# A change to a kernel

A Trainium2 kernel in Tile for eight cores. Each change is traced through the code before it is run; then its result is given, and at the end why.

## The inputs

From the reference program:

~~~python
D_MODEL = 1024
BATCH = 1
SEQ = 1024
DEPTH = 2
N_MIXERS = 2
PLE_DIM = 256
FFN_HIDDEN = ((8 * D_MODEL // 3 + 255) // 256) * 256
DA_HEADS = 8
DA_HEAD_DIM = D_MODEL // (2 * DA_HEADS)
Q_BLOCK = 128
NA_HEADS = 16
NA_HEAD_DIM = D_MODEL // NA_HEADS
GRID_W = 64
NA_KR = 8
NA_KC = 16
NORM_EPS = 1e-6
SUBLN_EPS = 1e-5
kernel_name = "hybrid_diffattn_natten_encoder"
_drawn_inputs = setup_float32
def setup_float32(seed: int = 0) -> dict:
    key = jax.random.key(0)
    ks = jax.random.split(key, 24)
    n_a = (DEPTH + 1) // 2
    n_b = DEPTH // 2
    D, F = D_MODEL, FFN_HIDDEN
    f32 = jnp.float32
    def nrm(k, shape, scale):
        return jax.random.normal(k, shape, f32) * scale
    return {
        "x": nrm(ks[0], (BATCH, SEQ, D), 1.0),
        "p": nrm(ks[1], (DEPTH, BATCH, SEQ, PLE_DIM), 1.0),
        "norm_mix": 1.0 + nrm(ks[2], (DEPTH, D), 0.05),
        "norm_ffn": 1.0 + nrm(ks[3], (DEPTH, D), 0.05),
        "norm_ple": 1.0 + nrm(ks[4], (DEPTH, D), 0.05),
        "norm_final": 1.0 + nrm(ks[5], (D,), 0.05),
        "da_w_qkv": nrm(ks[6], (n_a, D, 3 * D), D ** -0.5),
        "da_w_o": nrm(ks[7], (n_a, D, D), D ** -0.5),
        "da_lambda_q1": nrm(ks[8], (n_a, DA_HEAD_DIM), 0.1),
        "da_lambda_k1": nrm(ks[9], (n_a, DA_HEAD_DIM), 0.1),
        "da_lambda_q2": nrm(ks[10], (n_a, DA_HEAD_DIM), 0.1),
        "da_lambda_k2": nrm(ks[11], (n_a, DA_HEAD_DIM), 0.1),
        "da_subln": 1.0 + nrm(ks[12], (n_a, 2 * DA_HEAD_DIM), 0.05),
        "na_w_qkv": nrm(ks[13], (n_b, D, 3 * D), D ** -0.5),
        "na_b_qkv": nrm(ks[14], (n_b, 3 * D), 0.02),
        "na_rpb": nrm(ks[15], (n_b, NA_HEADS, 2 * NA_KR - 1, 2 * NA_KC - 1), 0.5),
        "na_w_o": nrm(ks[16], (n_b, D, D), D ** -0.5),
        "ffn_w_gate": nrm(ks[17], (DEPTH, D, F), D ** -0.5),
        "ffn_w_up": nrm(ks[18], (DEPTH, D, F), D ** -0.5),
        "ffn_w_down": nrm(ks[19], (DEPTH, F, D), F ** -0.5),
        "ple_w_proj": nrm(ks[20], (DEPTH, PLE_DIM, D), PLE_DIM ** -0.5),
        "ple_w_gate": nrm(ks[21], (DEPTH, D, D), D ** -0.5),
    }
def setup_float32(seed=0):
    import zlib
    import numpy as np
    out = dict(_drawn_inputs(seed))
    spreads = {}
    factors = {'norm_ple': 6.074, 'da_lambda_k1': 8.0, 'da_lambda_q2': 8.0, 'na_b_qkv': 4.336}
    for name, (base, spread) in spreads.items():
        noise = np.random.default_rng([zlib.crc32(name.encode()), seed]).standard_normal(out[name].shape)
        drawn = base * np.exp(spread * noise) if base else spread * noise
        out[name] = __import__('jax').numpy.asarray(drawn.astype(out[name].dtype))
    for name, factor in factors.items():
        out[name] = (out[name] * factor).astype(out[name].dtype)
    return out
def setup_inputs():
    return {k: jnp.asarray(v).astype(jnp.bfloat16) for k, v in setup_float32(0).items()}
~~~

## The kernel

This version passes the check below. Parts that the changes do not touch are left out, as marked.

~~~python
import math
from contextlib import ExitStack
import numpy as np
import ml_dtypes
import concourse.bass as bass
from concourse import mybir
from concourse.libnrt import PhysicalAddress, get_dma_mask_from_physical, logical_to_physical_core_id
BF = mybir.dt.bfloat16
F32 = mybir.dt.float32
AF = mybir.ActivationFunctionType
ALU = mybir.AluOpType
AX = mybir.AxisListType
ALL8 = ("core_a", "core_b", "hbm")
GROUPS = [list(range(8))]
D = 1024
FF = 2816
def input_shard_spec():
    return {
        "x": (None, ALL8, None),
        "p": (None, None, ALL8, None),
        "na_rpb": (None, ALL8, None, None),
    }
def _consts():
# ... lines 24 to 34 left out
    for c in range(8):
        s8 = 8.0 * 2.0 ** (-(c + 1))
        left = np.stack([-s8 * one, -s8 * one, s8 * hi, s8 * lo])
        kpos[c, 0] = 1.0
        kpos[c, 1:, 0] = left[:, None, :]
        kpos[c, 1:, 1] = -left[:, None, :]
        corr[c] = -2.0 * s8 * np.maximum(d[None, :] - d[:, None], 0)
    cols = np.arange(64)
    cs = np.clip(cols - 8, 0, 48)
    ok = (cols[None, :] >= cs[:, None]) & (cols[None, :] < cs[:, None] + 16)
    mask = np.where(ok, 0.0, -1e30).astype(np.float32)
    mask = np.concatenate([mask[::-1], mask[::-1]], 0)
# ... lines 47 to 52 left out
def kernel(tc, ins, outs):
# ... lines 54 to 61 left out
    rpb_pad = nc.dram_tensor("rpb_pad", [30, 128], BF)
    lam_init = 0.8 - 0.6 * math.exp(0.0)
    V, S, G, T, Y = nc.vector, nc.scalar, nc.gpsimd, nc.tensor, nc.sync
    x = ins["x"]
    PSUM = bass.MemoryType.PSUM
    es = ExitStack()
    ET = mybir.EngineType
    ORD = {ET.PE, ET.Activation, ET.DVE, ET.Pool, ET.SP}
    const = es.enter_context(tc.tile_pool(name="const", bufs=1))
    wpool = es.enter_context(tc.tile_pool(name="w", bufs=13))
    acts = es.enter_context(tc.tile_pool(name="acts", bufs=1))
    idf = const.tile([128, 2, 128], BF, name="idf")
    ident, flip = idf[:, 0, :], idf[:, 1, :]
    gnat = [const.tile([n, 128], BF, name=f"gnat{n}") for n in (16, 32)]
    gT = const.tile([128, 3, 2, 8], F32, name="gT")
    neghalf = const.tile([128, 2], F32, name="neghalf")
    idones = const.tile([128, 2, 128], F32, name="idones")
    G.memset(idones[:, 1, :], 1.0)
    G.memset(neghalf[:], -0.5)
    neglam = const.tile([128, 1], F32, name="neglam")
    subl = const.tile([128, 1], F32, name="subl")
    h = acts.tile([128, D], F32, name="h")
    hb = acts.tile([128, D], BF, name="hb")
    hT = acts.tile([128, 8, 128], BF, name="hT")
    xown = acts.tile([128, D], BF, name="xown")
    pps = acts.tile([128, 2, 256], BF, name="pps")
    pT = acts.tile([128, 2, 2, 128], BF, name="pT")
    pp = acts.tile([128, 2, D], BF, name="pp")
    recv = acts.tile([128, 8, 128], BF, name="recv")
    send = acts.tile([128, 8, 128], BF, name="send")
    recv2 = acts.tile([128, 8, 128], BF, name="recv2")
    send2 = acts.tile([128, 8, 128], BF, name="send2")
    aT = acts.tile([128, 22, 128], BF, name="aT")
    gfin = acts.tile([128, D], BF, name="gfin")
    wq1 = acts.tile([128, 8, 3, 128], BF, name="wq1")
    bias = acts.tile([128, 15, 64], BF, name="bias")
    bq = acts.tile([128, 3], F32, name="bq")
    bvr = acts.tile([128, 128], BF, name="bvr")
    def std(src2d):
        nk = src2d.shape[0] // 128
        def load(gate):
            t = wpool.tile([128, nk, 1024], BF, name="wt", tag="w")
            if gate is not None:
                G.tensor_copy(t[0:1, 0, 0:1], gate)
            Y.dma_start(out=t[:], in_=src2d.rearrange("(k p) c -> p k c", p=128))
            return t
        return load
    late = []
    def gu_load(layer, c):
        gsrc = ins["ffn_w_gate"][layer].rearrange("(k p) f -> p k f", p=128)
        usrc = ins["ffn_w_up"][layer].rearrange("(k p) f -> p k f", p=128)
        def load(gate):
            t = wpool.tile([128, 8, 512], BF, name="gu", tag="w")
            if gate is not None:
                G.tensor_copy(t[0:1, 0, 0:1], gate)
                G.tensor_copy(t[0:1, 0, 256:257], gate)
            Y.dma_start(out=t[:, :, 0:256], in_=gsrc[:, :, c * 256:(c + 1) * 256])
            def up(gate=None):
                if gate is not None:
                    G.tensor_copy(t[0:1, 0, 256:257], gate)
                Y.dma_start(out=t[:, :, 256:512], in_=usrc[:, :, c * 256:(c + 1) * 256])
            if (layer, c) in ((0, 6), (1, 7)):
                late.append(up)
            else:
                up()
            return t
        return load
    def wp_load(gate):
        t = wpool.tile([128, 2, 2, 1024], BF, name="wpt", tag="w")
        Y.dma_start(out=t[:], in_=ins["ple_w_proj"].rearrange("l (k p) c -> p l k c", p=128))
        return t
    plan = [wp_load]
    for layer in range(2):
        w_o = ins["da_w_o"][0] if layer == 0 else ins["na_w_o"][0]
        plan += [std(w_o[i * 512:(i + 1) * 512, :]) for i in range(2)]
        plan += [gu_load(layer, c) for c in range(11)]
        plan += [std(ins["ffn_w_down"][layer, i * 512:min(i * 512 + 512, FF), :]) for i in range(6)]
        plan += [std(ins["ple_w_gate"][layer, i * 512:(i + 1) * 512, :]) for i in range(2)]
    issued = []
    def issue_to(n, gate=None):
        while len(issued) < n:
            issued.append(plan[len(issued)](gate))
            gate = None
    def weight(i):
        issue_to(i + 1)
        return issued[i]
    def rstd(pool, ss, n, eps, tag):
        r = pool.tile([128, n], F32, name=f"rs_{tag}")
        ms = pool.tile([128, n], F32, name=f"ms_{tag}")
        G.tensor_scalar(ms[:], ss, eps, None, ALU.add)
        G.tensor_tensor(r[:], ms[:], neghalf[:, 0:n], ALU.pow)
        return r
    PIECES = [(0, 1), (1, 2), (2, 4), (4, 6), (6, 8)]
    A2A = "R P S F -> S P R F"
    def opened(dsts, n):
        stack = ExitStack()
        cc = stack.enter_context(tc.collective(replica_groups=GROUPS, shared_outs=[d[:] for d in dsts], sems=n))
        return cc, stack
    def alltoall(cc, stack, dst, src):
        cc.remote_dma_broadcast_einops(dst[:], src[:], remote_sem=cc.sems[0], rearrange=A2A)
        cc.wait_inc(cc.sems[0], 16, acquire=[dst[:]])
        stack.close()
    def at(tiles, k, pieces=None):
        for (a, b), t in zip(pieces or PIECES, tiles):
            if k < b:
                return t[:, :, k - a, :]
    def fold(w, a0, a1, layer, ks=range(8), eng=None):
        for k in ks:
            w2 = w[:, k, a0:a1, :].rearrange("p a c -> p (a c)")
            (eng or V).tensor_scalar(w2, w2, gT[:, 0, layer, k:k + 1], None, ALU.mult)
    with tc.tile_pool(name="l0", bufs=1) as l0, \
         tc.tile_pool(name="ps0", bufs=2, space=PSUM) as ps0:
        Q = l0.tile([128, 2, 1024], BF, name="Q")
        K = l0.tile([128, 2, 2, 1024], BF, name="K")
        Vt = l0.tile([128, 8, 132], BF, name="Vt")
        corr = l0.tile([128, 128], BF, name="corr")
        negm = l0.tile([128, 2, 2, 2, 66], BF, name="negm")
        G.memset(negm[:], 0.0)
        mx = l0.tile([128, 8, 2, 2], F32, name="mx")
        def unit_a(j, i):
# ... lines 182 to 184 left out
            if j == 0 and i % 3 == 2:
                sa = ps0.tile([128, 512], F32, name="sa", tag="tp", bufs=1)
            else:
                sa = ps0.tile([128, 512], F32, name="sa", tag="sa")
# ... lines 189 to 199 left out
        def row_max(j):
            V.tensor_reduce(negm[:, j % 2, :, :, 64], mx[:, 2 * j:2 * j + 2], AX.X, ALU.max, negate=True)
        def finish_a(j):
            pm = ps0.tile([128, 2, 2, 128], F32, name="pm", tag="tp", bufs=1)
            for m in range(2):
                for q2 in range(2):
                    T.matmul(pm[0:66, m, q2, :], negm[:, j % 2, q2, m, :], ident, start=True, stop=True)
            S.copy(Q[64:65, :, j * 256:(j + 1) * 256], pm[64:65].rearrange("p m a b -> p m (a b)"))
        with tc.tile_pool(name="l0a", bufs=1) as l0a:
            wq = l0a.tile([128, 8, 3, 128], BF, name="wq")
            xA = [l0a.tile([128, 8, b - a, 128], BF, name=f"xA{a}") for a, b in PIECES]
            xn = l0a.tile([128, D], BF, name="xn")
            ss = l0a.tile([128, 2], F32, name="ss")
            sub_row = l0.tile([1, 128], BF, name="sub_row")
            lam4 = l0.tile([128, 4, 64], BF, name="lam4")
            brow = l0.tile([3, 128], BF, name="brow")
            msk = l0.tile([128, 64], BF, name="msk")
            rp = l0.tile([30, 128], BF, name="rp")
            tab = l0.tile([128, 15, 64], BF, name="tab")
            wsrc = ins["da_w_qkv"][0].rearrange("(k p) c -> p k c", p=128)
            def ld_wq(j):
                q, me = (S, pid_s) if j < 2 else (Y, pid)
                q.dma_start(out=wq[:, :, j, :], in_=wsrc[:, :, bass.ds(me * 128 + j * 1024, 128)])
            with tc.manual_schedule(engines=ORD):
                cc, stack = opened(xA, 5)
                wz = l0a.tile([128, 512], BF, name="wz")
                V.memset(wz[:], 0.0)
                wm = ps0.tile([128, 512], F32, name="wm", tag="sb", bufs=3)
                def warm_x(n, w=512):
                    for i in range(n):
                        T.matmul(wm[:, 0:w], wz[:, 0:128], wz[:, 0:w], start=True, stop=True)
# ... lines 231 to 239 left out
                pid = nc.sync.partition_id()
                S.activation(xn[:, 0:512], xown[:, 0:512], AF.Square, scale=1.0 / 32, accum_out=ss[:, 0:1])
                V.scalar_tensor_tensor(xn[:, 512:1024], xown[:, 512:1024], 1.0 / 1024, xown[:, 512:1024], ALU.mult, ALU.mult,
                                       accum_out=ss[:, 1:2])
                ms = l0a.tile([128, 1], F32, name="msx")
                V.tensor_scalar(ms[:], ss[:, 1:2], ss[:, 0:1], 1e-6, ALU.add, ALU.add)
                rsx = l0a.tile([128, 1], F32, name="rsx")
                G.tensor_tensor(rsx[:], ms[:], neghalf[:, 0:1], ALU.pow)
                tpg = ps0.tile([128, 16], BF, name="tpg", tag="tp", bufs=1)
                T.transpose(tpg[:], gnat[0][:], ident[0:16, 0:16])
# ... lines 250 to 252 left out
                for i, (a, b) in enumerate(PIECES):
                    cs = slice(a * 128, b * 128)
                    V.tensor_scalar(xn[:, cs], xown[:, cs], rsx[:], None, ALU.mult)
                for i, (a, b) in enumerate(PIECES):
                    tpx = ps0.tile([128, b - a, 128], BF, name=f"tpx{i}", tag=("po", "sa", "po", "sa", "tp")[i],
# ... lines 258 to 261 left out
                    if i % 2:
                        V.tensor_copy(hT[:, a:b, :], tpx[:])
                    else:
                        S.copy(hT[:, a:b, :], tpx[:])
                    cc.remote_dma_broadcast_einops(xA[i][:], hT[:, a:b, :], remote_sem=cc.sems[i],
# ... lines 267 to 297 left out
                for n in range(2):
                    pqs[0, n] = ps0.tile([128, 512], F32, name="pq", tag="sb", bufs=3)
                for n in range(2):
                    pqs[1, n] = ps0.tile([128, 512], F32, name="pk", tag="po")
                def mm_qk(j, n, i):
                    for k in range(*PIECES[i]):
                        T.matmul(pqs[j, n][:], wq[:, k, j, :], at(xA, k)[:, n * 4:(n + 1) * 4, :],
                                 start=(k == 0), stop=(k == 7))
                def ev_q(n):
                    cs = slice(n * 512, (n + 1) * 512)
                    for m in range(2):
                        S.copy(Q[0:64, m, cs], pqs[0, n][m * 64:(m + 1) * 64, :])
                def ev_k(n):
                    cs = slice(n * 512, (n + 1) * 512)
                    for m in range(2):
                        S.copy(K[0:64, 0, m, cs], pqs[1, n][m * 64:(m + 1) * 64, :])
                def dup_k(n, m):
                    cs = slice(n * 512, (n + 1) * 512)
                    V.tensor_copy(K[0:64, 1, m, cs], K[0:64, 0, m, cs])
                pvs = {}
                def mm_v(tt):
                    n = tt // 4
                    if tt % 4 == 0:
                        pvs[n] = ps0.tile([128, 4, 128], F32, name="pv", tag="sb", bufs=3)
                    for k in range(8):
                        T.matmul(pvs[n][:, tt % 4, :], at(xA, k)[:, tt, :], wq[:, k, 2, :],
                                 start=(k == 0), stop=(k == 7))
                    if tt % 4 == 3:
                        S.copy(Vt[:, n * 4:(n + 1) * 4, 0:128], pvs[n][:])
# ... lines 327 to 364 left out
        with tc.tile_pool(name="l0p", bufs=1) as l0p, tc.tile_pool(name="l0s", bufs=3) as l0s:
            PT = [l0p.tile([128, 8, 2, 256], BF, name=f"PT{i}") for i in range(2)]
            def unit_b(j, kt):
                sb = ps0.tile([128, 2, 256], F32, name="sb", tag="sb", bufs=3)
                qa, qb = 2 * j, 2 * j + 1
                ks = slice(kt * 128, (kt + 1) * 128)
                q0 = j * 256
                for m in range(2):
                    o = sb[:, m, :]
                    KL, KR = K[0:69, 0, m, ks], K[0:69, 1, m, ks]
# ... lines 375 to 378 left out
                    elif kt == qa:
                        T.matmul(o, KL, Q[0:69, m, q0:q0 + 256], start=True, stop=False)
                        T.matmul(o[:, 0:128], corr[:], ident, start=False, stop=True)
                    else:
                        T.matmul(o[:, 0:128], KR, Q[0:69, m, q0:q0 + 128], start=True, stop=True)
                        T.matmul(o[:, 128:256], KL, Q[0:69, m, q0 + 128:q0 + 256], start=True, stop=False)
                        T.matmul(o[:, 128:256], corr[:], ident, start=False, stop=True)
                S.activation(PT[j % 2][:, kt], sb[:], AF.Exp, scale=0.125)
            pos = {}
            def av_start(j):
                for q2 in range(2):
                    if j < 3:
                        po = ps0.tile([128, 2, 132], F32, name="po", tag="po")
                        pos[j, q2] = [po[:, m, :] for m in range(2)]
                    else:
                        pos[j, q2] = [ps0.tile([128, 132], F32, name=f"po{m}", tag=("sa", "po")[q2])[:] for m in range(2)]
            def av_mm(j, q2, m, kt):
                T.matmul(pos[j, q2][m][:, 0:129], PT[j % 2][:, kt, m, q2 * 128:(q2 + 1) * 128], Vt[:, kt, 0:129],
                         start=(kt == 0), stop=(kt == 7))
            st = {}
            def fin(j, i, q2s=(0, 1)):
                late = j >= 2
                if i == 0 and q2s[0] == 0:
                    st["r"] = l0s.tile([128, 2, 2], F32, name="r")
                    st["o2"] = l0s.tile([128, 2, 128], F32, name="o2")
                    st["o1"] = l0s.tile([128, 2, 129], F32, name="o1")
                    V.memset(st["o1"][:, :, 128:129], (128 * 1e-5) ** 0.5)
                    st["oss"] = l0s.tile([128, 2], F32, name="oss")
                    st["rs"] = l0s.tile([128, 2], F32, name="rs")
                    st["on"] = l0s.tile([128, 2, 129], BF, name="on")
                r, o2, o1, oss, rs, on = (st[k] for k in ("r", "o2", "o1", "oss", "rs", "on"))
                if i == 4:
                    c = slice(q2s[0], q2s[-1] + 1)
                    G.tensor_tensor(rs[:, c], oss[:, c], neghalf[:, 0:len(q2s)], ALU.pow)
                for q2 in q2s:
                    if i == 0:
                        for m in range(2):
                            V.reciprocal(r[:, q2, m:m + 1], pos[j, q2][m][:, 128:129])
                    if i == 1 and j < 3:
                        if q2 == 0:
                            r2 = st["r2"] = l0s.tile([128, 2], F32, name="r2")
                            V.tensor_scalar(r2[:], r[:, :, 1], neglam[:], None, ALU.mult)
                        S.activation(o2[:, q2, :], pos[j, q2][1][:, 0:128], AF.Copy, scale=st["r2"][:, q2:q2 + 1])
                    elif i == 1:
                        V.tensor_scalar(o2[:, q2, :], pos[j, q2][1][:, 0:128], r[:, q2, 1:2], neglam[:], ALU.mult, ALU.mult)
                    if i == 2:
                        V.scalar_tensor_tensor(o1[:, q2, 0:128], pos[j, q2][0][:, 0:128], r[:, q2, 0:1], o2[:, q2, :], ALU.mult, ALU.add)
                    if i == 3:
                        if j == 2:
                            V.scalar_tensor_tensor(on[:, q2, :], o1[:, q2, :], 1.0 / 128, o1[:, q2, :], ALU.mult, ALU.mult,
                                                   accum_out=oss[:, q2:q2 + 1])
                        else:
                            S.activation(on[:, q2, :], o1[:, q2, :], AF.Square, scale=128 ** -0.5, accum_out=oss[:, q2:q2 + 1])
                    if i == 5:
                        V.tensor_scalar(on[:, q2, 0:128], o1[:, q2, 0:128], rs[:, q2:q2 + 1], None, ALU.mult)
                if i == 6:
                    tpo = ps0.tile([128, len(q2s), 128], BF, name="tpo", tag="tp", bufs=1)
# ... lines 436 to 438 left out
                    if late:
                        V.tensor_scalar(dst, tpo[:], subl[:], None, ALU.mult)
                    else:
                        S.activation(dst, tpo[:], AF.Copy, scale=subl[:])
            def av_tail(j, i):
                if i == 0:
                    for q2 in range(2):
                        av_mm(j, q2, 0, 7)
                for kt in range(8):
                    av_mm(j, i, 1, kt)
            def small():
                tpsb = ps0.tile([128, 64], BF, name="tpsb", tag="tp", bufs=1)
                T.transpose(tpsb[:, 16:48], gnat[1][:], ident[0:32, 0:32])
                T.transpose(tpsb[:, 0:1], sub_row[:], ident[0:1, 0:1])
                T.transpose(tpsb[:, 4:7], brow[:], ident[0:3, 0:3])
                S.copy(gT[:, 1:3].rearrange("p a l k -> p (a l k)"), tpsb[:, 16:48])
                S.activation(subl[:], tpsb[:, 0:1], AF.Copy, scale=1.0 - lam_init)
                V.tensor_copy(bq[:], tpsb[:, 4:7])
                V.tensor_scalar(bq[:, 0:1], bq[:, 0:1], 0.125, None, ALU.mult)
            def small1():
                ldot = l0.tile([128, 2, 64], F32, name="ldot")
                lsum = st["lsum"] = l0.tile([128, 2], F32, name="lsum")
                l4 = lam4[:].rearrange("p (a b) d -> p a b d", b=2)
                V.tensor_tensor(ldot[:], l4[:, :, 0, :], l4[:, :, 1, :], ALU.mult)
                V.tensor_reduce(lsum[:], ldot[:], AX.X, ALU.add)
            def small2():
                lexp = st["lexp"] = l0.tile([128, 2], F32, name="lexp")
                S.activation(lexp[:], st["lsum"][:], AF.Exp)
            def small3():
                lexp = st["lexp"]
                V.tensor_tensor(neglam[:], lexp[:, 1:2], lexp[:, 0:1], ALU.subtract)
                V.tensor_scalar(neglam[:], neglam[:], -lam_init, None, ALU.add)
            FIN = {2: (0, 1), 3: (2,), 4: (3,), 5: (4,), 6: (5,), 7: (6,)}
            def periods():
# ... lines 473 to 504 left out
            def pt_tr(l):
                tpp = ps0.tile([128, 2, 128], BF, name="tpp", tag="tp", bufs=1)
                for k in range(2):
                    T.transpose(tpp[:, k, :], pps[:, l, k * 128:(k + 1) * 128], ident)
                V.tensor_copy(pT[:, l], tpp[:])
            def pp_mm(l, n):
                ppp = ps0.tile([128, 512], F32, name="ppp", tag="sb", bufs=3)
                for k in range(2):
                    T.matmul(ppp[:], pT[:, l, k, :], wp[:, l, k, n * 512:(n + 1) * 512], start=(k == 0), stop=(k == 1))
                S.activation(pp[:, l, n * 512:(n + 1) * 512], ppp[:], AF.Copy, scale=0.5)
            def warm0(n):
                wt = ps0.tile([128, 512], F32, name="warm0", tag="sb", bufs=3)
                for i in range(n):
                    T.matmul(wt[:], ident, xown[:, 0:512], start=True, stop=True)
            wp = weight(0)
            cc, stack = opened([recv], 1)
            with tc.manual_schedule(engines=ORD):
# ... lines 522 to 556 left out
                fold(wq1, 0, 3, 1)
                V.tensor_tensor(bias[:], tab[:], msk[:].unsqueeze(1).to_broadcast([128, 15, 64]), ALU.add)
    alltoall(cc, stack, recv, send)
    with tc.manual_schedule(engines=ORD):
        late.pop()(recv[0:1, 0, 0:1])
        issue_to(12, gate=recv[0:1, 0, 0:1])
    ps = es.enter_context(tc.tile_pool(name="ps2", bufs=3, space=PSUM))
    wk = es.enter_context(tc.tile_pool(name="wk", bufs=2))
    def tr_half(src_bf, hf, gi, layer):
        tp = ps.tile([128, 4, 128], BF, name="tph", tag="tp")
        for k in range(4):
            kk = hf * 4 + k
            T.transpose(tp[:, k, :], src_bf[:, kk * 128:(kk + 1) * 128], ident)
        V.tensor_tensor(hT[:, hf * 4:(hf + 1) * 4, :], tp[:],
                        gT[:, gi, layer, hf * 4:(hf + 1) * 4].unsqueeze(2).to_broadcast([128, 4, 128]), ALU.mult)
    def warm(n):
        wt = ps.tile([128, 512], F32, name="warm", tag="tp")
        for i in range(n):
            T.matmul(wt[:], ident, xown[:, 0:512], start=True, stop=True)
    def half(n):
        return slice(n * 512, (n + 1) * 512)
    def sq_half(ss2, n, scale):
        junk = wk.tile([128, 512], BF, name="junk2")
        S.activation(junk[:], hb[:, half(n)], AF.Square, scale=scale, accum_out=ss2[:, n:n + 1])
    def rstd2(ss2, eps, tag):
        ms = wk.tile([128, 1], F32, name="ms")
        V.tensor_scalar(ms[:], ss2[:, 1:2], ss2[:, 0:1], eps, ALU.add, ALU.add)
        r = wk.tile([128, 1], F32, name=f"rs_{tag}")
        G.tensor_tensor(r[:], ms[:], neghalf[:, 0:1], ALU.pow)
        return ms, r
    def residual(lhs, nk, wts, resid, gi, layer, mid=None):
        ss2 = wk.tile([128, 2], F32, name="ss2")
        prs = [ps.tile([128, 512], F32, name="pr", tag="acc", bufs=2) for n in range(2)]
        both = nk - 6 if nk > 8 else 0
        def mm(n, k):
            T.matmul(prs[n][:], lhs(k), wts(k, half(n)), start=(k == 0), stop=(k == nk - 1))
        for k in range(both):
            for n in range(2):
                mm(n, k)
        for n in range(2):
            cut = nk - 3 if n else nk
            for k in range(both, cut):
                mm(n, k)
            if n:
                tr_half(hb, 0, gi, layer)
                for k in range(cut, nk):
                    mm(n, k)
            V.tensor_tensor(hb[:, half(n)], prs[n][:], resid[:, half(n)], ALU.add)
            sq_half(ss2, n, 1.0 / 16)
        if mid:
            mid(0)
        tr_half(hb, 1, gi, layer)
        if mid:
            mid(1)
        ms, rh = rstd2(ss2, 4e-6, "b")
        return prs, ms, rh
    def spread(rs):
        dg = wk.tile([128, 128], F32, name="dgr", bufs=1)
        V.tensor_scalar(dg[:], idones[:, 0, :], rs[:], None, ALU.mult)
        prb = ps.tile([128, 128], F32, name="prb", tag="tp")
        T.matmul(prb[:], idones[:, 1, :], dg[:], start=True, stop=True)
        return prb
    def update_h(prs, resid):
        for n in range(2):
            V.tensor_tensor(h[:, half(n)], prs[n][:], resid[:, half(n)], ALU.add)
    P1C = [(i * 256, (i + 1) * 256) for i in range(4)]
    def block_tail(layer, mixT, resid, pre, region, gather=None):
        base = 1 + 21 * layer
        wo = [weight(base + i) for i in range(2)]
        if layer:
            warm(6)
        pgs = {}
        def mm_gu(c, ks):
            gu = weight(base + 2 + c)
            if c not in pgs:
                pgs[c] = ps.tile([128, 4, 128], F32, name="pg", tag="mm")
            for b in range(4):
                for k in ks:
                    T.matmul(pgs[c][:, b, :], gu[:, k, b * 128:(b + 1) * 128], hT[:, k, :],
                             start=(k == 0 and (b == 0 or len(ks) == 8)), stop=(k == 7 and (b == 3 or len(ks) == 8)))
        def glu(c):
            pg = pgs.pop(c)
            u = wk.tile([128, 4, 128], F32, name="u")
            V.tensor_tensor(u[:], pg[:], rB[:].unsqueeze(1).to_broadcast([128, 4, 128]), ALU.mult)
            th = wk.tile([128, 2, 128], F32, name="th", bufs=1)
            S.activation(th[:], u[:, 0:2, :], AF.Tanh)
            V.scalar_tensor_tensor(th[:], th[:], 1.0, u[:, 0:2, :], ALU.add, ALU.mult)
            V.scalar_tensor_tensor(aT[:, 2 * c:2 * c + 2, :], th[:], 2.0, u[:, 2:4, :], ALU.mult, ALU.mult)
        prs, ms, rh = residual(lambda k: mixT[:, k, :], 8, lambda k, cs: wo[k // 4][:, k % 4, cs], resid, 1, layer,
                               lambda n: mm_gu(n, range(4)))
        mm_gu(0, range(4, 8))
        prb = spread(rh)
        rB = wk.tile([128, 128], F32, name="rB", bufs=1)
        V.tensor_copy(rB[:], prb[:])
        mm_gu(1, range(4, 8))
        update_h(prs, resid)
        region.close()
        glu(0)
        glu(1)
        for c in range(2, 11):
            mm_gu(c, range(8))
            glu(c)
        wd = [weight(base + 13 + i) for i in range(6)]
        hq = wk.tile([128, D], F32, name="hq", bufs=1)
        V.tensor_tensor(hq[:], h[:], pp[:, layer, :], ALU.add)
        cc = pre()
        region = ExitStack()
        region.enter_context(tc.manual_schedule(engines=ORD))
        wg = [weight(base + 19 + i) for i in range(2)]
        pzs = [ps.tile([128, 512], F32, name="pz", tag="mm") for n in range(2)]
        def mm_z(kh, ns=range(2)):
            for n in ns:
                for k in range(kh * 4, kh * 4 + 4):
                    T.matmul(pzs[n][:], hT[:, k, :], wg[k // 4][:, k % 4, half(n)], start=(k == 0), stop=(k == 7))
        prs, ms, rh = residual(lambda k: aT[:, k, :], 22, lambda k, cs: wd[k // 4][:, k % 4, cs], h, 2, layer,
                               lambda n: mm_z(0, (n,)))
        for n in range(2):
            V.tensor_tensor(hb[:, half(n)], prs[n][:], hq[:, half(n)], ALU.add)
        mm_z(1)
        ss3 = wk.tile([128, 3], F32, name="ss3")
        tz = wk.tile([128, D], BF, name="tz", bufs=1)
        gz = wk.tile([128, D], BF, name="gz", bufs=1)
        parts = P1C if layer else [(0, 128), (128, 256)] + P1C[1:]
        def gate_act(i):
            a, b = parts[i]
            n = a // 512
            S.activation(tz[:, a:b], pzs[n][:, a - n * 512:b - n * 512], AF.Tanh, scale=rh[:])
            V.tensor_tensor(gz[:, a:b], tz[:, a:b], pp[:, layer, a:b], ALU.mult)
        def gate_add(i):
            a, b = parts[i]
            V.tensor_tensor(hb[:, a:b], gz[:, a:b], hb[:, a:b], ALU.add)
        def add_ms():
            V.tensor_scalar(ms[:], ss3[:, 1:2], ss3[:, 0:1], 1e-6, ALU.add, ALU.add)
        ms = wk.tile([128, 1], F32, name="ms")
        if layer == 0:
            for i in range(5):
                gate_act(i)
                gate_add(i)
                for g in {1: (0,), 3: (1,), 4: (2, 3, 4)}.get(i, ()):
                    gather(cc[0], g)
            for n in range(2):
                V.tensor_tensor(h[:, half(n)], prs[n][:], hq[:, half(n)], ALU.add)
            def rest():
                for i in range(2):
                    S.activation(tz[:, half(i)], hb[:, half(i)], AF.Square, scale=1.0 / 32, accum_out=ss3[:, i:i + 1])
                ms2 = wk.tile([128, 1], F32, name="ms2")
                V.tensor_scalar(ms2[:], ss3[:, 1:2], ss3[:, 0:1], 1e-6, ALU.add, ALU.add)
                rs = wk.tile([128, 1], F32, name="rs_m")
                G.tensor_tensor(rs[:], ms2[:], neghalf[:, 0:1], ALU.pow)
                return rs
            def update():
                for n in range(2):
                    V.tensor_tensor(h[:, half(n)], gz[:, half(n)], h[:, half(n)], ALU.add)
            return rest, update, region, cc
        for i in (0, 1):
            gate_act(i)
        for i in (0, 1):
            gate_add(i)
        for i in (2, 3):
            gate_act(i)
        G.tensor_tensor(hg[:], hb[:, 0:512], gfin[:, 0:512], ALU.mult)
        S.activation(tz[:, 0:512], hb[:, 0:512], AF.Square, scale=1.0 / 32, accum_out=ss3[:, 0:1])
        for i in (2, 3):
            gate_add(i)
        S.activation(tz[:, 512:768], hb[:, 512:768], AF.Square, scale=1.0 / 32, accum_out=ss3[:, 1:2])
        V.scalar_tensor_tensor(tz[:, 768:1024], hb[:, 768:1024], 1.0 / 1024, hb[:, 768:1024], ALU.mult, ALU.mult,
                               accum_out=ss3[:, 2:3])
        add_ms()
        if layer == 1:
            return ms, ss3, region, cc
    with tc.tile_pool(name="l1", bufs=1) as l1, tc.tile_pool(name="l1s", bufs=5) as l1s:
        P1 = [(0, 1), (1, 2), (2, 4), (4, 6), (6, 8)]
        hA = [l1.tile([128, 8, b - a, 128], BF, name=f"hA{a}") for a, b in P1]
        rsA = l1.tile([128, 8, 129], F32, name="rsA")
        rsS = l1.tile([128, 129], F32, name="rsS")
        ones = l1.tile([128, 128], BF, name="ones")
        G.memset(ones[:], 1.0)
        region = ExitStack()
        region.enter_context(tc.manual_schedule(engines=ORD))
        def gather(cc, i):
            a, b = P1[i]
            tpx = ps.tile([128, b - a, 128], BF, name="tpx", tag="tp")
            for k in range(a, b):
                T.transpose(tpx[:, k - a, :], hb[:, k * 128:(k + 1) * 128], ident)
            S.copy(hT[:, a:b, :], tpx[:])
            cc.remote_dma_broadcast_einops(hA[i][:], hT[:, a:b, :], remote_sem=cc.sems[i],
                                           repeat="R p k t -> S p R k t")
            warm((3, 2, 1, 0, 1)[i])
        rest, update, region, (cc, stack) = block_tail(0, recv, xown, lambda: opened(hA + [rsA], 6), region, gather)
        issue_to(24)
        bflat = bias[:].rearrange("p a b -> p (a b)")
        pqs = [ps.tile([128, 512], F32, name="pq1", tag="mm") for n in range(2)]
        pks = [ps.tile([128, 512], F32, name="pk1", tag="acc", bufs=2) for n in range(2)]
        def mm_qk1(i):
            for n in range(2):
                for j, p in ((0, pqs[n]), (1, pks[n])):
                    for k in range(*P1[i]):
                        T.matmul(p[:], wq1[:, k, j, :], at(hA, k, P1)[:, n * 4:(n + 1) * 4, :], start=(k == 0), stop=(k == 7))
        if True:
            def rs_bcast():
                rs = rest()
                rhi = l1.tile([128, 2], BF, name="rhi")
                V.tensor_copy(rhi[:, 0:1], rs[:])
                V.tensor_tensor(rhi[:, 1:2], rs[:], rhi[:, 0:1], ALU.subtract)
                rhf = l1.tile([128, 2], F32, name="rhf")
                V.tensor_copy(rhf[:], rhi[:])
                dhl = l1.tile([128, 2, 128], BF, name="dhl")
                for i in range(2):
                    V.tensor_scalar(dhl[:, i, :], ident, rhf[:, i:i + 1], None, ALU.mult)
                prs = ps.tile([128, 128], F32, name="prs", tag="tp")
                for i in range(2):
                    T.matmul(prs[:], ones[:], dhl[:, i, :], start=(i == 0), stop=(i == 1))
                V.tensor_copy(rsS[:, 0:128], prs[:])
                V.tensor_copy(rsS[:, 128:129], rs[:])
                cc.remote_dma_broadcast_einops(rsA[:], rsS[:], remote_sem=cc.sems[5], repeat="R p f -> S p R f")
            cc.wait_inc(cc.sems[0], 16, acquire=[hA[0][:]])
            mm_qk1(0)
            for i in range(1, 5):
                cc.wait_inc(cc.sems[i], 16, acquire=[hA[i][:]])
                if i < 4:
                    mm_qk1(i)
                if i == 2:
                    rs_bcast()
            cc.wait_inc(cc.sems[5], 16, acquire=[rsA[:]])
            stack.close()
        update()
        QB = l1.tile([128, 16, 2, 64], BF, name="QB")
        V.memset(QB[:], 0.0)
        issue_to(32, gate=hA[4][0:1, 0, 0, 0:1])
        KT = l1.tile([128, 1024], BF, name="KT")
        mm_qk1(4)
        tqk = [wk.tile([128, D], F32, name="hq", bufs=1), l1.tile([128, 512], F32, name="tqk")]
        def views(n):
            rr = slice(n * 4, (n + 1) * 4)
            return rr, tqk[n][:, 0:512]
        def ev_tq(n):
            rr, tq = views(n)
            V.tensor_tensor(tq.rearrange("p (r t) -> p r t", t=128), pqs[n][:].rearrange("p (r t) -> p r t", t=128), rsA[:, rr, 0:128], ALU.mult)
        def ev_tk(n):
            rr, tq = views(n)
            kt = KT[:, n * 512:(n + 1) * 512].rearrange("p (r t) -> p r t", t=128)
            V.tensor_tensor(kt, pks[n][:].rearrange("p (r t) -> p r t", t=128), rsA[:, rr, 0:128], ALU.mult)
        def ev_qb(n):
            tq = tqk[n][:, 0:512]
            for hh in range(2):
                hs = slice(hh * 64, (hh + 1) * 64)
                S.activation(QB[hs, n * 8:(n + 1) * 8, hh, :], tq[hs, :].rearrange("p (a b) -> p a b", b=64),
                             AF.Identity, bias=bq[hs, 0:1], scale=0.125)
        VE = l1.tile([128, 8, 128], BF, name="VE")
        VO = l1.tile([128, 8, 128], BF, name="VO")
        pvs1 = {}
        HALVES = [(slice(0, 64), 0), (slice(64, 128), 1)]
        def make_v(tt):
            t4 = tt // 4
            if tt % 4 == 0:
                pvs1[t4] = ps.tile([128, 4, 128], F32, name="pv1", tag="tp")
            for k in range(8):
                for hs, hh in HALVES:
                    T.matmul(pvs1[t4][hs, tt % 4, :], at(hA, k, P1)[:, tt, hs], wq1[:, k, 2, :], start=(k == 0), stop=(k == 7))
        def ev_v(t4):
            t0 = t4 * 4
            ve = VE[:, t0:t0 + 4, :]
            V.tensor_tensor(ve, pvs1[t4][:], rsA[:, t0:t0 + 4, 128:129].to_broadcast([128, 4, 128]), ALU.mult)
            G.tensor_tensor(ve, ve, bvr[:].unsqueeze(1).to_broadcast([128, 4, 128]), ALU.add)
        def odd_v(t4):
            t0 = t4 * 4
            G.tensor_copy(VO[0:64, t0:t0 + 4, :], VE[64:128, t0:t0 + 4, :])
            if t4 == 0:
                G.tensor_copy(VO[64:128, 0:3, :], VE[0:64, 1:4, :])
            else:
                G.tensor_copy(VO[64:128, 3:7, :], VE[0:64, 4:8, :])
        cc, stack = opened([recv2], 1)
        s2 = send2[:].rearrange("p a b -> p (a b)")
        sps, Ps, PTs, po = {}, {}, {}, {}
        def first(r):
            return min(max(r - 4, 0), 8)
        def st_s(r):
            r0 = first(r)
            ro = (r0 - r + 7) * 64
            sp = ps.tile([128, 512], F32, name="sp", tag="mm")
            for hs, hh in HALVES:
                T.matmul(sp[hs, :], QB[:, r, hh, :], KT[:, r0 * 64:r0 * 64 + 512], start=True, stop=False)
            for hs, hh in HALVES:
                T.matmul(sp[hs, :], flip[:, hs], bflat[:, ro:ro + 512], start=False, stop=True)
            nm = l1s.tile([128, 1], F32, name="nm")
            V.tensor_reduce(nm[:], sp[:], AX.X, ALU.max, negate=True)
            nms[r], sps[r] = nm, sp
        nms = {}
        def st_e(r):
            Ps[r] = l1s.tile([128, 512], BF, name="P")
            S.activation(Ps[r][:], sps[r][:], AF.Exp, bias=nms[r][:], accum_out=sums[:, r:r + 1])
        sums = l1.tile([128, 16], F32, name="sums")
        rsum = l1.tile([128, 16], BF, name="rsum")
        GRP = [(0, 4), (4, 8), (8, 12), (12, 15), (15, 16)]
        pts = {}
        def st_t(r):
            if r == 15:
                pts[r] = [ps.tile([128, 2, 128], BF, name=f"ptp{i}", tag=t) for i, t in enumerate(("tp", "mm"))]
            else:
                p = ps.tile([128, 4, 128], BF, name="ptp", tag="tp")
                pts[r] = [p[:, 0:2, :], p[:, 2:4, :], p]
            for c in range(4):
                for hs, hh in HALVES:
                    T.transpose(pts[r][c // 2][hs, c % 2, :], Ps[r][:, c * 128 + hh * 64:c * 128 + hh * 64 + 64], ident)
        def st_c(r):
            PTs[r] = l1s.tile([128, 4, 128], BF, name="PTs", bufs=4)
            if r == 15:
                S.copy(PTs[r][:, 0:2, :], pts[r][0][:])
                V.tensor_copy(PTs[r][:, 2:4, :], pts[r][1][:])
            elif r not in (0, 3, 5, 8, 10):
                V.tensor_copy(PTs[r][:], pts[r][2][:])
            else:
                S.copy(PTs[r][:], pts[r][2][:])
        def st_av(r):
            r0 = first(r)
            g = r // 4 + r // 15
            a, b = GRP[g]
            ri, n = r - a, (b - a) * 64
            if ri == 0:
                po[g] = ps.tile([128, n], F32, name="po1", tag="acc", bufs=2)
            for hh in range(2):
                hs = slice(hh * 64, (hh + 1) * 64)
                for c in range(4):
                    vv = VE[:, r0 // 2 + c, hs] if r0 % 2 == 0 else VO[:, (r0 - 1) // 2 + c, hs]
                    T.matmul(po[g][hs, ri * 64:(ri + 1) * 64], vv, PTs[r][:, c, hs], start=(c == 0), stop=(c == 3))
            if r == b - 1:
                V.tensor_tensor(s2[:, a * 64:b * 64], po[g][:], rbs[g][:, 0:n], ALU.mult)
        rbs = {}
        def st_rb(r):
            for g, (a, b) in enumerate(GRP):
                if r == b - 1:
                    n = (b - a) * 64
                    rb = ps.tile([128, 256], F32, name="rb", tag="tp")
                    for q in range(a, b):
                        for hs, hh in HALVES:
                            T.matmul(rb[hs, (q - a) * 64:(q - a + 1) * 64], rsum[:, q:q + 1].to_broadcast([128, 64]),
                                     ident[:, hs], start=True, stop=True)
                    rbs[g] = wk.tile([128, 256], F32, name="rbs")
                    S.copy(rbs[g][:, 0:n], rb[:, 0:n])
        def st_r(r):
            for a, b in GRP:
                if r == b - 1:
                    V.reciprocal(sums[:, a:b], sums[:, a:b])
                    V.tensor_copy(rsum[:, a:b], sums[:, a:b])
        ev_tq(0)
        ev_qb(0)
        ev_tk(0)
        make_v(0)
        ev_tq(1)
        ev_tk(1)
        for i in range(20):
            if 0 <= i - 2 < 16:
                st_r(i - 2)
            if i < 16:
                st_s(i)
            for tt in ((1,), (2, 3), (4, 5), (6, 7))[i] if i < 4 else ():
                make_v(tt)
            if i == 2:
                ev_v(0)
            if i == 3:
                ev_v(1)
                ev_qb(1)
            if i in (5, 6):
                odd_v(i - 5)
            if 0 <= i - 2 < 16:
                st_t(i - 2)
                st_c(i - 2)
            if i < 16:
                st_e(i)
            if 0 <= i - 4 < 16:
                st_av(i - 4)
            if 0 <= i - 3 < 16:
                st_rb(i - 3)
        alltoall(cc, stack, recv2, send2)
        late.pop()(recv2[0:1, 0, 0:1])
        issue_to(34, gate=recv2[0:1, 0, 0:1])
    fin_p = es.enter_context(tc.tile_pool(name="fin", bufs=1))
    of = fin_p.tile([128, 4, 256], BF, name="of")
    o3 = out[0].rearrange("(r p) f -> p r f", p=128)
    oall = [fin_p.tile([128, 8, 256], BF, name=f"oall{n}") for n in range(4)]
    hg = fin_p.tile([128, 512], F32, name="hg")
    def pre1():
        for o in oall:
            G.memset(o[:], 0.0)
        return opened(oall, 4)
    ms, ss3, region, (cc, stack) = block_tail(1, recv2, h, pre1, region)
    ms2 = wk.tile([128, 1], F32, name="ms2")
    V.tensor_scalar(ms2[:], ss3[:, 2:3], ms[:], None, ALU.add)
    rs = wk.tile([128, 1], F32, name="rs_z")
    G.tensor_tensor(rs[:], ms2[:], neghalf[:, 0:1], ALU.pow)
    for i in range(2):
        S.activation(of[:, i, :], hg[:, i * 256:(i + 1) * 256], AF.Copy, scale=rs[:])
        c = slice((i + 2) * 256, (i + 3) * 256)
        V.scalar_tensor_tensor(of[:, i + 2, :], hb[:, c], rs[:], gfin[:, c], ALU.mult, ALU.mult)
    region.close()
    ORDER = (0, 2, 1, 3)
    for arm in tc.SwitchCoreId([ET.Pool], n=512):
        me = arm.logical % 8
        phys = [logical_to_physical_core_id(arm.logical - me + r, arm.node_id_4, trn_type="TRN2") for r in range(8)]
        masks = [get_dma_mask_from_physical(q, phys[0]) for q in phys]
        root = PhysicalAddress.from_phys(phys[0])
        for i in ORDER:
            cc.remote_dma(oall[i][:, me, :], of[:, i, :], remote_sem=cc.sems[i], pid=root.pnc, routing_id=root.rid,
                          dma_engine_mask=masks[me])
        if me == 0:
            for i in ORDER:
                cc.wait_inc(cc.sems[i], sum(bin(m).count("1") for m in masks), acquire=[oall[i][:]])
    stack.close()
    for i in ORDER:
        nc.sync.dma_start(out=o3[:, :, i * 256:(i + 1) * 256], in_=oall[i][:])
    es.close()
~~~

## The check

Each version is built for the chip and then run in the instruction-level simulator with its race detector on. The run must end, and the outputs must be finite and agree with the reference within bounds. A version can fail by a data race, a semaphore race, a deadlock, NaN or inf, wrong values, a read of memory that it has not written, or a refusal by the build. The simulator fills memory that was never written with NaN and refuses most reads of bytes that still belong to an earlier tile. Tile gives a tile its slot at its first write; tiles of one tag take their slots in the order in which the code first writes them, while other ready work may be reordered; a deadlock over slots is found when the kernel is built.

## Change 1, to the kernel above

~~~diff
--- before.py
+++ after.py
@@ -685,8 +685,6 @@
         def gate_add(i):
             a, b = parts[i]
             V.tensor_tensor(hb[:, a:b], gz[:, a:b], hb[:, a:b], ALU.add)
-        def add_ms():
-            V.tensor_scalar(ms[:], ss3[:, 1:2], ss3[:, 0:1], 1e-6, ALU.add, ALU.add)
         ms = wk.tile([128, 1], F32, name="ms")
         if layer == 0:
             for i in range(5):
@@ -719,9 +717,9 @@
         for i in (2, 3):
             gate_add(i)
         S.activation(tz[:, 512:768], hb[:, 512:768], AF.Square, scale=1.0 / 32, accum_out=ss3[:, 1:2])
+        V.tensor_scalar(ms[:], ss3[:, 0:1], 1e-6, None, ALU.add)
         V.scalar_tensor_tensor(tz[:, 768:1024], hb[:, 768:1024], 1.0 / 1024, hb[:, 768:1024], ALU.mult, ALU.mult,
                                accum_out=ss3[:, 2:3])
-        add_ms()
         if layer == 1:
             return ms, ss3, region, cc
     with tc.tile_pool(name="l1", bufs=1) as l1, tc.tile_pool(name="l1s", bufs=5) as l1s:
@@ -941,11 +939,13 @@
         return opened(oall, 4)
     ms, ss3, region, (cc, stack) = block_tail(1, recv2, h, pre1, region)
     ms2 = wk.tile([128, 1], F32, name="ms2")
-    V.tensor_scalar(ms2[:], ss3[:, 2:3], ms[:], None, ALU.add)
+    V.tensor_scalar(ms2[:], ss3[:, 1:2], ss3[:, 2:3], ms[:], ALU.add, ALU.add)
     rs = wk.tile([128, 1], F32, name="rs_z")
     G.tensor_tensor(rs[:], ms2[:], neghalf[:, 0:1], ALU.pow)
+    V.tensor_scalar(of[:, 0, 128:256], hg[:, 128:256], rs[:], None, ALU.mult)
     for i in range(2):
-        S.activation(of[:, i, :], hg[:, i * 256:(i + 1) * 256], AF.Copy, scale=rs[:])
+        c = (slice(0, 128) if i == 0 else slice(256, 512))
+        S.activation(of[:, i, 0:c.stop - c.start], hg[:, c], AF.Copy, scale=rs[:])
         c = slice((i + 2) * 256, (i + 3) * 256)
         V.scalar_tensor_tensor(of[:, i + 2, :], hb[:, c], rs[:], gfin[:, c], ALU.mult, ALU.mult)
     region.close()
~~~

### Trace

1. The diff, in order.
 - Hunk 1 deletes the closure `add_ms`, which wrote `ms` from `ss3` columns 0 and 1.
 - Hunk 2 deletes its call and puts `V.tensor_scalar(ms[:], ss3[:, 0:1], 1e-6, None, ALU.add)` between the ScalarE square of 512:768 and the VectorE square of 768:1024. It touches `ms` (pool `wk`, tag `ms`) and `ss3`.
 - Hunk 3 changes `ms2` to take `ss3[:, 1:2]` with two column scalars. It adds a VectorE write of `of[:, 0, 128:256]` and narrows the ScalarE write for i = 0 to 128 columns.
 - No PSUM bank, collective semaphore or new tile is involved.

2. Does any caller of `add_ms` remain? The layer 0 path returns `rest, update, region, cc`, and `rest` builds its own `ms2`. The only call stood before `if layer == 1`, and it is deleted too. No name dangles.

3. Is the sum still the same? Before, `ms` = ss3[1] + ss3[0] + 1e-6, then `ms2` = ss3[2] + `ms`. Now `ms` = ss3[0] + 1e-6 and `ms2` = (ss3[1] + ss3[2]) + `ms`. Each of the three partial sums enters once and the epsilon once. Only fp32 rounding order differs, which is negligible against a bf16 output.

4. Does each `ss3` column have its writer before its read? Column 0 comes from `S.activation(tz[:, 0:512], ... accum_out=ss3[:, 0:1])`, coded before the new `ms` write. Column 1 comes from the 512:768 square and column 2 from the VectorE square, both inside `block_tail`, ahead of `ms2`. The reads of columns 0 and 1 cross from ScalarE to VectorE; Tile follows tile accesses and emits the semaphores, within the manual order too. Column 2 and `ms` stay on VectorE. The Trainium skill's VectorE page says a back-to-back read of a just-written statistic is stale without a semaphore. Here `ms2` follows the accumulating square that writes column 2 directly, as an ordinary read-after-write on `ss3`, which Tile's dependency tracking orders.

5. Can the moved `ms` write stall the manual order? VectorE runs gate_add(2), gate_add(3), `ms`, the 768:1024 square. The `ms` write waits on the first ScalarE square, which needs `hb[:, 0:512]` from gate_add(0) and (1) and an accumulator slot. Both adds are earlier on VectorE. On ScalarE that square comes after gate_act(3)'s Tanh and needs nothing from VectorE beyond these. The second ScalarE square needs gate_add(2), earlier than `ms`. All edges point backwards; there is no cycle.

6. Does the slot of `ms` hold? Tag `ms` in `wk` has two buffers. In layer 1 the first writes are the two `rstd2` calls and then this tile, the same order as before. The third takes the slot of the first `rstd2` tile, whose last reader is its `ALU.pow` on GpSimd, before `spread(rh)`. That release lies far upstream. The returned `ms` is read by `ms2`, and no further `ms` tile is written meanwhile.

7. Are the operands of the new `ms2` legal? The input is SBUF fp32 [128, 1]; the two pointer scalars `ss3[:, 2:3]` and `ms[:]` are both fp32, meeting the skill's shared-dtype rule for two scalars. All start at partition 0, so no quadrant clash. The new `of` multiply reads fp32 SBUF `hg`, an fp32 scalar, and writes bf16 SBUF.

8. Do the output pieces cover `of`?
 - VectorE: of[0][128:256] = hg[128:256] · rs.
 - i = 0: c = 0:128, so ScalarE writes `of[:, 0, 0:128]` from hg[0:128]; c is rebound to 512:768 for of[2].
 - i = 1: c = 256:512, width 256, so of[1] is filled from hg[256:512]; then c = 768:1024 for of[3].
 Every column is written once; the two engines' pieces of of[0] are disjoint.
 `hg` has all 512 columns from `G.tensor_tensor(hg[:], ...)` earlier, before `rs` on the same GpSimd queue, and Tile orders each reader on it.

9. Does the send of of[0] wait for both writers? `cc.remote_dma(oall[i][:, me, :], of[:, i, :], ...)` names the whole of `of[:, 0, :]`, overlapping both the VectorE and the ScalarE write, so both become dependencies. The second send is of[2], a later VectorE write, so this stream already needs waits on either engine. The remote counts follow `masks`, and 256 columns per send are unchanged.

10. Weighing: every partial sum, column and slot is accounted for, and no reversed wait appears. The riskiest new access is the VectorE half of `of[:, 0, 128:256]`, read by the first remote DMA. It is closed by that call's source operand `of[:, i, :]`, which makes Tile wait on both writers. The forecast is a pass.

Verdict before the run: it passes the check (chance of passing: 94 in 100).

### Result

The version passed the check.

## Why change 1 passed

A near version read memory that it had not written, or went out of bounds:

~~~text
concourse.bass_interp.WorkerFailure: Worker process crashed during simulation: 2 (exit code 1), 6 (exit code 1)
Worker 2 raised RuntimeError: Attempt to read data for sbuf tensor of_2523 (id: 232) accessed memory that's potentially conflicting with
- hA0_1076 (line 727, id: 98)
(The other workers' errors are in this exception's `raised`, and on stderr.)
~~~

From that version to this one:

~~~diff
--- before.py
+++ after.py
@@ -945,5 +945,5 @@
     V.tensor_scalar(of[:, 0, 128:256], hg[:, 128:256], rs[:], None, ALU.mult)
     for i in range(2):
-        c = slice(i * 256, (i + 1) * 128 + i * 128)
+        c = (slice(0, 128) if i == 0 else slice(256, 512))
         S.activation(of[:, i, 0:c.stop - c.start], hg[:, c], AF.Copy, scale=rs[:])
         c = slice((i + 2) * 256, (i + 3) * 256)
~~~

The change splits `of[:, 0, :]` between two engines, so the weakest place is whether the pieces still fill every column that `cc.remote_dma(oall[i][:, me, :], of[:, i, :], ...)` sends. That call reads all 256 columns of each block. VectorE writes `of[:, 0, 128:256]`. The line `c = (slice(0, 128) if i == 0 else slice(256, 512))` gives ScalarE 128 columns for i = 0 and the full 256 for i = 1. Blocks 2 and 3 keep their 256-column writes.

The near version had `slice(i * 256, (i + 1) * 128 + i * 128)`. At i = 0 that is 0:128, the same. At i = 1 it is 256:384, so only `of[:, 1, 0:128]` is written and `of[:, 1, 128:256]` has no writer. The message says a read of `of_2523` touched memory potentially conflicting with `hA0_1076`, a tile of the closed pool `l1`. The message does not print the reading instruction, but `cc.remote_dma` is the only reader of `of` in the code and block 1 is the only block with an unwritten part, so the read is the send of `of[:, 1, :]`.

The deciding rule is the check's: most reads of bytes never written, or still belonging to an earlier tile, are refused, the send's read of `of` included. The norm also stays whole: `ms` carries column 0 and 1e-6, and `ms2` adds columns 1 and 2.

On a chip. No chip run of this version is shown, and a pass in the simulator leaves that open.

The trace in hindsight. The forecast was right. Step 8 decided it: it evaluated the slice for both trips, 0:128 and 256:512, and found every column of `of` written once, which is exactly what the near version lacks at i = 1. Step 9 supplied the other half, that each send reads all of `of[:, i, :]`. The pass settles the doubts of steps 4 to 6 as far as the simulator goes: the moved `ms` write draws no race report and no deadlock.

To carry over. When a change splits one tile's write between engines using slices computed from a loop index, evaluate the slice at every trip and check that the pieces together cover all that the later send reads.
